# A change to a kernel

A Trainium2 kernel in Tile. Each change is traced through the code before it is run; then its result is given, and at the end why.

## The inputs

From the reference program:

~~~python
D_MODEL = 1024
BATCH = 1
SEQ = 256
DEPTH = 1
CHUNK = 64
Q_BLOCK = 128
MIX_WIDTH = D_MODEL
HG_WIDTH = MIX_WIDTH // 2
HG_HEADS = 4
HG_DK = HG_WIDTH // HG_HEADS
FOX_WIDTH = MIX_WIDTH - HG_WIDTH
FOX_HEADS = 8
FOX_DH = FOX_WIDTH // FOX_HEADS
IN_COLS = 4 * HG_WIDTH + 3 * FOX_WIDTH + FOX_HEADS
N_EXPERT_GROUPS = 4
EXPERTS_PER_GROUP = 4
N_EXPERTS = N_EXPERT_GROUPS * EXPERTS_PER_GROUP
TOP_K = 2
EXPERT_HIDDEN = D_MODEL // 2
NORM_EPS = 1e-6
NEG_INF = -1e30
DEPTH_2 = 2
RMS_EPS = 1e-6
D_FF = 2816
SSD_WIDTH = D_MODEL
SSD_HEADDIM = 64
SSD_HEADS = SSD_WIDTH // SSD_HEADDIM
SSD_GROUPS = 2
SSD_HPG = SSD_HEADS // SSD_GROUPS
SSD_STATE = 128
SSD_CONV = 5
SSD_CHUNK = 128
SSD_XBC = SSD_WIDTH + 2 * SSD_GROUPS * SSD_STATE
MLA_HEADS = 8
MLA_Q_LORA = D_MODEL // 4
MLA_KV_LORA = D_MODEL // 8
MLA_NOPE = 64
MLA_ROPE = 32
MLA_QK = MLA_NOPE + MLA_ROPE
MLA_V = 64
MLA_WIDTH = MLA_HEADS * MLA_V
ROPE_BASE = 10000.0
ATTN_BLOCK = 128
CONV_WIDTH = D_MODEL // 2
CONV_K = 3
def setup_inputs(seed=0):
    out = dict(first_inputs(seed))
    for name, value in second_inputs(seed + 1).items():
        if name != "x":
            out[name + "_2"] = value
    return out
def setup_inputs(seed=0):
    import zlib
    import numpy as np
    out = dict(_drawn_inputs(seed))
    spreads = {}
    factors = {'hg_norm': 2.831,
     'b_expert': 3.204,
     'mla_q_norm_2': 2.732,
     'mla_k_head_norm_2': 2.678,
     'b_group': 3.161}
    for name, (base, spread) in spreads.items():
        noise = np.random.default_rng([zlib.crc32(name.encode()), seed]).standard_normal(out[name].shape)
        drawn = base * np.exp(spread * noise) if base else spread * noise
        out[name] = __import__('jax').numpy.asarray(drawn.astype(out[name].dtype))
    for name, factor in factors.items():
        out[name] = (out[name] * factor).astype(out[name].dtype)
    return out
~~~

## The kernel

This version passes the check below. Parts that the changes do not touch are left out, as marked.

~~~python
import math
from contextlib import ExitStack
import numpy as np
import concourse.bacc as bacc
import concourse.bass as bass
import concourse.tile as tile
from concourse import bass_utils, mybir
F32 = mybir.dt.float32
F32R = mybir.dt.float32r
BF16 = mybir.dt.bfloat16
I32 = mybir.dt.int32
AF = mybir.ActivationFunctionType
OP = mybir.AluOpType
AX = mybir.AxisListType
PSUM = bass.MemoryType.PSUM
P = 128
T = 256
TB = 2
D = 1024
KT = 8
CH = 2048
# ... lines 22 to 140 left out
def constants():
# ... lines 142 to 153 left out
    c["cf"] = np.concatenate([a for _, a in fc], axis=1).astype(np.float32)
# ... lines 155 to 160 left out
CF_OFF, CF_N = _offsets([("ident", 128), ("incl", 128), ("excl", 128), ("low", 128), ("lowi", 128),
                           ("esel", 16), ("w4", 4), ("half8", 32), ("iota", 128), ("inv", 16)])
# ... lines 163 to 168 left out
class Kern:
    def __init__(self, tc, ctx, io):
# ... lines 171 to 178 left out
        self.ps = ep(name="ps", bufs=1, space=PSUM)
# ... lines 180 to 187 left out
        self.turn, self.nmore, self.ready, self.slots, self.fine, self.first = 0, 0, [], [], False, None
        self.ident = self.cfs("ident")
# ... lines 190 to 200 left out
    def cfs(self, n):
        o, s = CF_OFF[n]
        return self.cf[:, o:o + s]
    def col(self, n, i=None):
        o, s = COL_OFF[n]
        return self.colt[:, o:o + s] if i is None else self.colt[:, o + i:o + i + 1]
# ... lines 207 to 209 left out
    def bank(self, tag="wk", bufs=None):
        return self.ps.tile([P, 512], F32, name=tag, tag=tag, bufs=bufs or 4)
    def load(self, ap, n=CH, sub=1024, eng=None):
        nc = self.nc
        w = Weights(sub)
        with self.tc.high_priority(offset=AHEAD):
            if self.ready:
                raw = self.ready.pop(0)
            else:
                raw = self.raw()
                for a in range(0, n, sub if self.fine else n):
                    s = slice(a, a + (sub if self.fine else n))
                    nc.sync.dma_start(raw[:, s], ap[:, s])
            for a in range(0, n, sub):
                hi = self.wp.tile([P, 1024], F32R, name="hi", tag="hi", bufs=5)
                lo = self.wp.tile([P, 1024], F32R, name="lo", tag="lo", bufs=5)
                s = slice(a, a + sub)
                nc.scalar.copy(hi[:, :sub], raw[:, s])
                (eng or nc.vector).tensor_tensor(lo[:, :sub], raw[:, s], hi[:, :sub].bitcast(F32), op=OP.subtract)
                w.hi.append(hi)
                w.lo.append(lo)
        return w
    def load_apart(self, ap):
# ... lines 233 to 237 left out
        for a in range(0, CH, 1024):
            s = slice(a, a + 1024)
            nc.scalar.copy(hi[:, s], raw[:, s])
# ... lines 241 to 286 left out
        self.both = (self.both if h else []) + [a[:, i].rearrange("p j t -> p (j t)") for i in range(4)]
        return [[a[:, i, j] for i in range(4)] for j in range(2)]
    def enter(self, h):
        gain = self.gains[0]
        if gain is None:
# ... lines 292 to 299 left out
        for k, ps in self.half_T(h):
# ... lines 301 to 320 left out
    def bcast(self, inv, pool=None):
        nc = self.nc
        ps = self.bank("acc")
# ... lines 324 to 327 left out
        nc.scalar.copy(o, ps[:, :T])
        return o
    def ffn(self, w, final=False):
        with self.tc.tile_pool(name="ffn", bufs=1) as fp:
            self._ffn(fp, self.io[w], final)
    def final_norm(self, fp):
        nc, rows = self.nc, self.io["rows"]
        row = fp.tile([P, D], F32, name="final")
# ... lines 336 to 343 left out
    def _ffn(self, fp, ap, final):
# ... lines 345 to 347 left out
        xh, xl = self.xT
        w, self.first = self.first or self.load(ap[0]), None
        first = [self.bank("acc") for _ in range(2)]
        for part in range(2):
            self.projW(first[part], w, part * 1024, 0, 4)
        self.enter(1)
        for part in range(2):
            self.projW(first[part], w, part * 1024, 4, 8)
        inv = self.final_norm(fp) if final else self.inv_rms()
        def hidden(banks):
            gu = fp.tile([P, 2, T], F32, name="gu", bufs=2)
            for part in range(2):
                nc.scalar.copy(gu[:, part], banks[part][:, T:])
                nc.vector.tensor_tensor(gu[:, part], banks[part][:, :T], gu[:, part], op=OP.add)
            nc.vector.tensor_tensor(gu, gu, invb.unsqueeze(1).to_broadcast([P, 2, T]), op=OP.mult)
            sg = fp.tile([P, T], F32, name="sg", bufs=2)
            nc.scalar.activation(sg, gu[:, 0], AF.Silu)
            h = fp.tile([P, T], F32, name="h", bufs=2)
            nc.vector.tensor_tensor(h, gu[:, 1], sg, op=OP.mult)
            hh = fp.tile([P, T], F32R, name="hh", bufs=4)
            hl = fp.tile([P, T], F32R, name="hl", bufs=4)
            nc.scalar.copy(hh, h)
            nc.vector.tensor_sub(hl, h, hh.bitcast(F32))
            return hh, hl
        def gate_up(j):
            w = self.load(ap[3 * (j // 2) + j % 2])
            ps = [self.bank() for _ in range(2)]
            for part in range(2):
                self.projW(ps[part], w, part * 1024)
            return ps
        def down(i, hs, acc):
            w = self.load(ap[3 * i + 2])
            for n in range(2):
                for t in range(TB):
                    ts = slice(t * P, (t + 1) * P)
                    if i == 10 and n == 1 and t == 1:
                        self.enter(0)
                    for j in range(2):
                        hh, hl = hs[j]
                        self.mm3(acc[t][n], hh[:, ts], hl[:, ts], *w(j * 1024 + n * 512, 512),
                                 i == 0 and j == 0, i == 10 and j == 1)
                    if i == 10:
                        self.add_to_X(t, n, acc[t][n], 0.5)
        ahead = 4 if final else 2
        ps = [first] + [gate_up(j) for j in range(1, ahead)]
        invb = self.bcast(inv)
        hs = [hidden(p) for p in ps]
        acc = None
        for j in range(2, 23):
            if ahead <= j < 22:
                hs.append(hidden(gate_up(j)))
            if j % 2 == 0:
                if acc is None:
                    acc = [[self.bank("acc") for _ in range(2)] for _ in range(TB)]
                down(j // 2 - 1, hs[:2], acc)
                hs = hs[2:]
    def block1(self):
        self.n512 = 6
        with self.tc.tile_pool(name="blk1", bufs=1) as mp:
            self._block1(mp)
    def projA(self, w_ap, xh, xl, tag="wk", between=None):
        ps = [self.bank(tag) for _ in range(TB)]
        for c in range(2):
            w = self.load(w_ap[c])
            for k in range(4):
                kk = c * 4 + k
                for t in range(TB):
                    ts = slice(t * P, (t + 1) * P)
                    self.mm3(ps[t], xh[kk][:, ts], xl[kk][:, ts], *w(k * 512, 512), kk == 0, kk == KT - 1)
                if k % 2 and between is not None:
                    between(c * 4 + k)
        return ps
    def _block1(self, mp):
        nc, io = self.nc, self.io
        win, wout = io["win"], io["wout"]
# ... lines 423 to 433 left out
        ps = self.projA(win[4:6], xh, xl, "acc", between)
# ... lines 435 to 443 left out
        iv2 = invb.unsqueeze(1).to_broadcast([P, 2, T])
# ... lines 445 to 473 left out
        for i in range(4):
            nc.vector.tensor_tensor_scan(b[:, i], self.ones.to_broadcast([P, T]), f[:, i], 0.0, op0=OP.mult, op1=OP.add)
# ... lines 476 to 482 left out
        H = dict(kT=kT, b=b, qT=qT, lev=lev, S=mp.tile([P, 4, TB, P], F32, name="S"),
                 SX=mp.tile([P, 4, P], F32, name="SX"))
# ... lines 485 to 487 left out
        fq = mp.tile([P, 4, T], F32, name="fq", tag="fq")
        fk = mp.tile([P, 4, T], F32, name="fk")
        fv = self.values65(mp)
        fo = mp.tile([P, TB, 8, 64], F32, name="fo")
        logits, turn, values = self.fox_steps(mp, fq, fk, fv, cum, fo)
        for c in range(2):
            for n, dst in ((0, fq), (1, fk)):
# ... lines 495 to 517 left out
        ps = self.projA(win[12:14], xh, xl, "acc", during_values)
# ... lines 519 to 521 left out
        ps = self.projA(win[6:8], xh, xl, "acc", during_gate)
        post = []
        gates = mp.tile([P, TB, 512], F32, name="hg", tag="fq")
# ... lines 525 to 531 left out
        self.slots = [s for h in range(2) for s in zip(*self.half_parts(h))]
        o = mp.tile([P, TB, 4, P], F32, name="ho", tag="hk")
        for t in range(TB):
            ps = self.bank()
            for h in range(4):
# ... lines 537 to 539 left out
                nc.tensor.matmul(r, H["S"][:, h, t], v[:, t, h * P:(h + 1) * P], start=t == 0, stop=True)
# ... lines 541 to 543 left out
        self.head_norm(mp, o, 4, P, post=post)
        acc = [[self.bank("acc") for _ in range(2)] for _ in range(TB)]
        ops = self.head_T(mp, fo, 8, 64, lambda i: self.col("fox_norm"))
        self.out_proj(acc, wout, 2, ops, True, False)
        ops = self.head_T(mp, o, 4, P, lambda i: hgn)
        def tail(n, t):
            self.add_to_X(t, n, acc[t][n], 1.0)
            self.moe_enter(n, t)
        self.out_proj(acc, wout, 0, ops, False, True, tail)
    def hgrn_diag(self, H):
        nc = self.nc
        diag = self.ident.unsqueeze(1).to_broadcast([P, 4, P])
        for hf in range(2):
# ... lines 557 to 561 left out
            nc.vector.tensor_tensor(H["S"][:, 2 * hf:2 * hf + 2].rearrange("p h t q -> p (h t) q"),
                                    ps.rearrange("p (a q) -> p a q", a=4), diag, op=OP.mult)
    def hgrn_levels(self, mp, H):
# ... lines 565 to 567 left out
        for li in range(8):
            ahead = self.hgrn_factors(mp, H, li + 1) if li < 7 else None
            yield
            self.hgrn_scores(H, li, C)
            C = ahead
# ... lines 573 to 587 left out
    def hgrn_scores(self, H, li, C):
        nc = self.nc
        S, SX, lev = H["S"], H["SX"], H["lev"]
        if li == 0:
# ... lines 592 to 594 left out
            nc.scalar.copy(SX.rearrange("p h q -> p (h q)"), ps)
            return
        mk = lev[:, (7 - li) * P:(8 - li) * P].unsqueeze(1).to_broadcast([P, 4, P])
        for hf in range(2):
# ... lines 599 to 603 left out
            nc.vector.copy_predicated(S[:, 2 * hf:2 * hf + 2].rearrange("p h t q -> p (h t) q"), mk,
                                      ps.rearrange("p (a q) -> p a q", a=4))
    def fox_cum(self, mp, xh, xl, invb):
# ... lines 607 to 610 left out
        nc.scalar.copy(fh, wf)
        nc.vector.tensor_sub(fl, wf, fh.bitcast(F32))
        ps = self.bank()
# ... lines 614 to 624 left out
    def fox_ln(self, rows):
# ... lines 626 to 629 left out
        nc.vector.tensor_tensor_scan(cum, self.ones[:8].to_broadcast([8, T]), x, 0.0, op0=OP.mult, op1=OP.add)
# ... lines 631 to 638 left out
    def fox_e(self, h, n):
        return self.esel[:, h:h + 1].to_broadcast([P, n])
    def fox_head(self, a, h):
        return a[64 * (h % 2):64 * (h % 2) + 64, h // 2]
    def fox_steps(self, mp, fq, fk, fv, cum, o):
        nc = self.nc
        e, hd = self.fox_e, self.fox_head
        units = [(1, 0, 0), (1, 1, 0), (1, 0, 2), (1, 1, 2), (0, 0, 0), (0, 1, 0)]
        st = {}
        def heads(u):
            t, par, j0 = units[u]
            return t, (t + 1) * P, [par + 2 * (j0 + j) for j in range(4 - 2 * t)]
        def logits(u):
            t, n, hs = heads(u)
            if u == 0:
                st["nh"] = self.split_rows(0, 8, cum[2], -1.0)
            ps = self.bank()
            for j, h in enumerate(hs):
                r = ps[:, j * n:(j + 1) * n]
                nc.tensor.matmul(r, hd(fq, h)[:, t * P:(t + 1) * P], hd(fk, h)[:, :n], start=True, stop=False)
                nc.tensor.matmul(r, e(h, P), st["nh"][:, :n], start=False, stop=False)
                nc.tensor.matmul(r[:, n - P:], self.identb, self.maskb[1], start=False, stop=True)
            p = st["p", u] = self.t512(mp, "p")
            self.softmax(mp, p, ps, len(hs), 1.0)
        def turn(u):
            p = st.pop(("p", u))
            ps = self.bank()
            for i in range(4):
                s = slice(i * P, (i + 1) * P)
                nc.tensor.transpose(ps[:, s], p[:, s], self.ident)
            pt = st["t", u] = self.t512(mp, "pt")
            self.evacuate(pt, ps, u % 2)
        def values(u):
            t, n, hs = heads(u)
            pt = st.pop(("t", u))
            ps = self.bank()
            nb = t + 1
            for j, h in enumerate(hs):
# ... lines 677 to 681 left out
            _, par, j0 = units[u]
            self.normalise_heads(mp, pair[:, j0:j0 + len(hs), par], ps, len(hs))
# ... lines 684 to 690 left out
    def raw(self, more=None):
        self.turn = (self.turn + 1) % (NRAW + self.nmore)
        if more if more is not None else self.turn < self.nmore:
# ... lines 694 to 701 left out
    def moe(self):
        with self.tc.tile_pool(name="moe", bufs=1) as mp:
            self._moe(mp)
    def whole(self, ap, last=False):
        self.wturn = (self.wturn + 1) % NWHOLE
        with self.tc.high_priority(offset=AHEAD):
# ... lines 708 to 712 left out
            for i, tag in enumerate(("hi", "lo")):
# ... lines 714 to 717 left out
    def moe_enter(self, n, t):
# ... lines 719 to 722 left out
        if t == 0:
            a = self.act.tile([P, 2, TB, 512], F32R, name=f"xt{n}", tag=f"x{n}")
# ... lines 725 to 750 left out
        with self.urgent():
            nc.scalar.copy(hi[:, t], x)
# ... lines 753 to 764 left out
        self.first = self.load_apart(ap[0])
# ... lines 766 to 776 left out
    def first_max(self, mp, name, p, n):
# ... lines 778 to 781 left out
        nc.vector.tensor_tensor(sc, p, m.to_broadcast([P, n, 4]), op=OP.is_equal)
        nc.vector.tensor_tensor(sc, sc, self.cfs("w4").unsqueeze(1).to_broadcast([P, n, 4]), op=OP.mult)
# ... lines 784 to 786 left out
        nc.vector.tensor_tensor(oh, sc, ms.to_broadcast([P, n, 4]), op=OP.is_equal)
        return m, oh
    def route(self, mp, inv):
# ... lines 790 to 793 left out
        ps = self.bank()
# ... lines 795 to 809 left out
        oh = o1[:, :, 0].unsqueeze(3).to_broadcast([P, TB, 4, 4])
# ... lines 811 to 827 left out
    def gates(self, mp, R):
# ... lines 829 to 846 left out
        iv = R["inv"].unsqueeze(2)
        nc.vector.tensor_tensor(den, den, iv.to_broadcast([P, TB, 4]), op=OP.mult)
# ... lines 849 to 854 left out
        for t in range(TB):
            wt = w[:, t].rearrange("p g e -> p (g e)").rearrange("p (i j) -> p i j", j=2)
            nc.vector.tensor_tensor(w[:, t], w[:, t], den[:, t].unsqueeze(2).to_broadcast([P, 4, 4]), op=OP.mult)
            nc.vector.tensor_copy(gt[:, t, :, 0:2], wt)
            nc.vector.tensor_copy(gt[:, t, :, 2:3], R["inv"][:, t:t + 1].unsqueeze(1).to_broadcast([P, 8, 1]))
        gp = mp.tile([P, TB, 8, 2, 3], F32R, name="gatep")
        nc.scalar.copy(gp[:, :, :, 0], gt)
        nc.vector.tensor_tensor(gp[:, :, :, 1], gt, gp[:, :, :, 0].bitcast(F32), op=OP.subtract)
        return gp
    def moe_pass(self, mp, R, p):
# ... lines 865 to 871 left out
        def start(g):
            G = groups[g] = dict(pm=mp.tile([P, TB, 4 * SLOTS], F32R, name="pm", bufs=2),
                                 x=mp.tile([P, KT, 4 * SLOTS], F32, name="xg", bufs=2),
                                 pt=mp.tile([P, 2, T], F32R, name="pT", bufs=2), y=[])
            with self.urgent():
                for t in range(TB):
                    nc.vector.tensor_tensor(G["pm"][:, t].rearrange("p (e s) -> p e s", e=4),
                                            self.cfs("iota")[:, :SLOTS].unsqueeze(1).to_broadcast([P, 4, SLOTS]),
# ... lines 880 to 893 left out
        def slots(g):
            G = groups[g]
# ... lines 896 to 900 left out
            gv = mp.tile([P, 2, 2, 3], F32, name="gsv", bufs=2)
            nc.vector.tensor_copy(gv.rearrange("p i a b -> p (i a b)"), ps[:, :12])
            for j in range(2):
                h = slice(64 * j, 64 * j + 64)
                nc.vector.tensor_tensor(gs[h, 2 * g:2 * g + 2, 0:1], gv[h, :, 0, j:j + 1], gv[h, :, 1, j:j + 1], op=OP.add)
            nc.vector.tensor_tensor(gs[:, 2 * g:2 * g + 2, 1:2], gv[:, :, 0, 2:3], gv[:, :, 1, 2:3], op=OP.add)
# ... lines 907 to 911 left out
            nc.scalar.copy(G["pt"].rearrange("p i t -> p (i t)"), ps)
        def two(out, x, c, wt, a, first, last):
            for j in range(2):
                h = slice(64 * j, 64 * j + 64)
                nc.tensor.matmul(out[h], x[:, c + 64 * j:c + 64 * j + 64], wt[j](a, 512), start=first, stop=last)
        def half(i, part, between=None):
            x = groups[i // 2]["x"]
            ps = self.bank()
            for c in range(2):
                wt = [self.whole(w[6 * (2 * i + j) + 2 * part + c], p or i == 7) for j in range(2)]
                for k in range(4):
                    if between is not None and k % 2 == 0:
                        between(4 * c + k)
                    two(ps, x[:, 4 * c + k], i % 2 * P, wt, k * 512, c == 0 and k == 0, c == 1 and k == 3)
# ... lines 926 to 933 left out
        def hidden_T(h):
# ... lines 935 to 938 left out
            with self.urgent():
                nc.scalar.copy(ht, ps)
            return ht
        def down(i, ht):
            G, acc = groups[i // 2], [self.bank("acc") for _ in range(2)]
            wt = [None, None]
            for n, c in ((0, 0), (0, 1), (1, 0), (1, 1)) if i == 7 else ((0, 0), (1, 0), (0, 1), (1, 1)):
                if wt[c] is None:
                    wt[c] = [self.whole(w[6 * (2 * i + j) + 4 + c], p or i == 7) for j in range(2)]
                for k in range(2):
                    two(acc[n], ht, (2 * c + k) * P, wt[c], k * 1024 + n * 512, c == 0 and k == 0, c == 1 and k == 1)
                if c == 1:
                    yh, yl = (mp.tile([P, 512], F32R, name=f"y{a}{i % 2}{n}") for a in "hl")
                    with self.urgent():
                        nc.scalar.copy(yh, acc[n])
                        nc.vector.tensor_sub(yl, acc[n], yh.bitcast(F32))
                    G["y"].append((n, i % 2, yh, yl))
        def place(g, n):
            G = groups[g]
            y = [a for a in G["y"] if a[0] == n]
            for t in range(TB):
                ps = self.bank()
                for q, (_, i, yh, yl) in enumerate(y):
# ... lines 962 to 969 left out
        for i in range(9):
# ... lines 971 to 986 left out
            if i:
                down(i - 1, ht)
        for n in range(2):
            place(3, n)
    def setup(self):
        nc, c = self.nc, self.const
        self.ones = c.tile([P, 1], F32, name="ones")
        nc.vector.memset(self.ones, 1.0)
        self.esel = c.tile([P, 16], F32R, name="esel")
        nc.vector.tensor_copy(self.esel, self.cfs("esel"))
        self.identb = c.tile([P, P], BF16, name="identb")
        nc.vector.tensor_copy(self.identb, self.ident)
# ... lines 999 to 1001 left out
        nc.vector.tensor_copy(self.exclb, self.cfs("excl"))
# ... lines 1003 to 1005 left out
        nc.vector.tensor_tensor(self.wr, self.col("wr").rearrange("p (k e) -> p k e", k=KT),
                                self.col("ffn_norm").unsqueeze(2).to_broadcast([P, KT, 20]), op=OP.mult)
        self.maskb = []
        for nm in ("low", "excl"):
            m = c.tile([P, P], BF16, name=f"mask_{nm}")
            nc.vector.tensor_scalar(m, self.cfs(nm), NEG, None, op0=OP.mult)
            self.maskb.append(m)
        self.rows48 = [self.zero_row(c, 0)]
    def zero_row(self, pool, i):
        z = pool.tile([P, T], F32R, name=f"rows{i}")
        self.nc.vector.tensor_scalar(z, self.ones.to_broadcast([P, T]), 0.0, None, op0=OP.mult)
        return z
    def split_rows(self, i, n, src, scale=1.0):
        nc = self.nc
        z = self.rows48[i]
        nc.scalar.activation(z[:n], src, AF.Copy, scale=scale)
        nc.vector.scalar_tensor_tensor(z[32:32 + n], src, scale, z[:n].bitcast(F32), op0=OP.mult, op1=OP.subtract)
        return z
    def mix_tables(self):
        nc = self.nc
        c = self.ctx.enter_context(self.tc.tile_pool(name="late", bufs=1))
        self.epair = c.tile([48, 16, 64], F32R, name="epair")
        nc.vector.tensor_copy(self.epair, self.cfs("esel")[:48].unsqueeze(2).to_broadcast([48, 16, 64]))
        self.rows48 += [self.zero_row(c, i) for i in range(1, 5)]
        posi = c.tile([P, TB], I32, name="posi")
        nc.scalar.dma_start(posi, self.io["pos"])
        posf = c.tile([P, TB], F32, name="posf")
        nc.vector.tensor_copy(posf, posi)
        ang = c.tile([P, 2, TB, 16], F32, name="ang")
        kk = c.tile([P, 2, TB, 16], F32, name="angk")
        for t in range(TB):
            nc.vector.tensor_scalar(ang[:, 1, t], self.cfs("inv"), posf[:, t:t + 1], None, op0=OP.mult)
        nc.vector.tensor_scalar(kk[:, 1], ang[:, 1], 1.0 / (2 * math.pi), None, op0=OP.mult)
        nc.vector.tensor_scalar(kk[:, 0], kk[:, 1], 0.25, None, op0=OP.add)
        nc.vector.tensor_copy(ang[:, 0], ang[:, 1])
# ... lines 1041 to 1057 left out
    def projW(self, ps, w, off, k0=0, k1=KT):
# ... lines 1059 to 1063 left out
    def projB2(self, ap, xh, xl, tag="acc", between=None):
        w = self.load(ap)
        ps = self.bank(tag)
        for j in range(2):
            self.projB(ps[:, j * T:(j + 1) * T], w, j * 1024, xh, xl)
            if between is not None:
# ... lines 1070 to 1072 left out
        return mp.tile([P, T], F32, name=name, tag="t256", bufs=6)
    def t512(self, mp, name):
        return mp.tile([P, 512], F32, name=name, tag="t512", bufs=self.n512)
    def mix(self, l):
        self.n512 = 6
        with self.tc.tile_pool(name=f"mix{l}", bufs=1) as mp:
            self._mix(l, mp)
    def _mix(self, l, mp):
        nc, io = self.nc, self.io
        win, wlat, wout = io[f"win2_{l}"], io[f"wlat_{l}"], io[f"wout2_{l}"]
        xh, xl = self.xT
        lat = mp.tile([P, TB, 448], F32, name="lat", tag="lat")
        lps = [self.bank("acc") for _ in range(TB)]
        for c in range(2):
            w = self.load(wlat[c], 4 * 448, 896)
            for k in range(4):
                for t in range(TB):
                    ts = slice(t * P, (t + 1) * P)
                    kk = c * 4 + k
                    self.mm3(lps[t][:, :448], xh[kk][:, ts], xl[kk][:, ts], *w(k * 448, 448), kk == 0, kk == KT - 1)
# ... lines 1093 to 1098 left out
        iv2 = invb.unsqueeze(1).to_broadcast([P, 2, T])
# ... lines 1100 to 1164 left out
        self.ssd_scan(l, mp, ssd, xs, zs, wout, mla, cv)
# ... lines 1166 to 1184 left out
    def conv3(self, l, mp, c, ps, cv):
# ... lines 1186 to 1188 left out
        nc.scalar.copy(sb, ps)
# ... lines 1190 to 1196 left out
                nc.vector.tensor_tensor(pp[:, 1:T + 1], o, cv["at"][i], op=OP.mult)
# ... lines 1198 to 1205 left out
                y = cv["y"][:, i]
                nc.vector.tensor_tensor(y, o, cv["at"][i], op=OP.mult)
    def conv_rms(self, mp, cv):
        nc = self.nc
        sel = self.cfs("half8").rearrange("p (i a) -> p i a", i=4)
        ps = self.bank()
        for c in range(2):
            sq = self.t512(mp, "cvsq").rearrange("p (a t) -> p a t", a=2)
            nc.scalar.activation(sq, cv["y"][:, 2 * c:2 * c + 2], AF.Square)
            for j in range(2):
                i = 2 * c + j
                nc.tensor.matmul(ps[:8, :T], sel[:, i], sq[:, j], start=i == 0, stop=i == 3)
        z = mp.tile([48, T], F32R, name="cvrow", tag="xp0")
        nc.vector.tensor_scalar(z, self.ones[:48].to_broadcast([48, T]), 0.0, None, op0=OP.mult)
        r = mp.tile([8, T], F32, name="cvr", tag="xp1")
        nc.vector.tensor_tensor(r, ps[:8, :T], cv["invb2"][:8], op=OP.mult)
        nc.vector.tensor_scalar(r, r, 1.0 / 64, EPS, op0=OP.mult, op1=OP.add)
        self.newton(r, r, self.t256(mp, "cvr1")[:8], self.t256(mp, "cvr2")[:8])
        nc.vector.tensor_tensor(r, r, cv["invb"][:8], op=OP.mult)
        nc.scalar.copy(z[:8], r)
        nc.vector.tensor_tensor(z[32:40], r, z[:8].bitcast(F32), op=OP.subtract)
        cv["row"] = z
    def conv_tile(self, l, mp, cv, i):
        nc = self.nc
        bp = self.bank()
        nc.tensor.matmul(bp[:, :T], self.epair[:, 2 * i:2 * i + 2].rearrange("p a q -> p (a q)"), cv["row"],
# ... lines 1232 to 1235 left out
        hh, hl = self.ring_parts(mp)
        nc.scalar.copy(hh, yn)
        nc.vector.tensor_sub(hl, yn, hh.bitcast(F32))
        return hh, hl
# ... lines 1240 to 1242 left out
        return (mp.tile([P, T], F32R, name="oh", tag="oh", bufs=4), mp.tile([P, T], F32R, name="ol", tag="ol", bufs=4))
    def out_tile(self, acc, wt, i, hh, hl, first, last, tail=None):
        for h in range(2):
            for t in range(TB):
                ts = slice(t * P, (t + 1) * P)
                self.mm3(acc[t][h], hh[:, ts], hl[:, ts], *wt(i * 1024 + h * 512, 512), first, last)
                if tail is not None:
                    tail(h, t)
    def out_proj(self, acc, w, c0, ops, first, last, tail=None):
        n = len(ops)
        for j in range(0, n, 2):
            wt = self.load(w[c0 + j // 2])
            if tail is not None and j == n - 2:
                for h in range(2):
                    for t in range(TB):
                        for i in range(2):
                            hh, hl = (a[:, t * P:(t + 1) * P] for a in ops[j + i])
                            self.mm3(acc[t][h], hh, hl, *wt(i * 1024 + h * 512, 512), False, i == 1)
                        tail(h, t)
                return
            for i in range(2):
                self.out_tile(acc, wt, i, *ops[j + i], first and j + i == 0, last and j + i == n - 1)
    def ssd_prepare(self, l, mp, lat):
# ... lines 1266 to 1269 left out
        nc.vector.tensor_tensor(raw, lat[:, :, 416:448], dtb.unsqueeze(1).to_broadcast([P, TB, 32]), op=OP.add)
# ... lines 1271 to 1278 left out
        nc.vector.tensor_tensor(nd, dt, ea.unsqueeze(1).to_broadcast([P, TB, 32]), op=OP.mult)
        tgt, src = [], []
        for d in range(2):
            rp = self.bank()
            tri = self.cfs(("incl", "lowi")[d])
            hd = slice(16 * d, 16 * d + 16)
            for t in range(TB):
                a, b = rp[:16, t * P:(t + 1) * P], rp[:16, T + t * P:T + (t + 1) * P]
                nc.tensor.matmul(a, nd[:, t, hd], tri, start=True, stop=True)
                nc.tensor.matmul(b, nd[:, t, hd], tri, start=True, stop=False)
                nc.tensor.matmul(b, ld[:, t, hd], self.ident, start=False, stop=True)
            tgt.append(self.split_rows(d, 16, rp[:16, :T], -1.0))
            src.append(self.split_rows(2 + d, 16, rp[:16, T:]))
        up = self.bank()
        nc.tensor.matmul(up[:, 0:16], self.cfs("low"), nd[:, 0, 0:16], start=True, stop=True)
        nc.tensor.matmul(up[:, 16:32], self.cfs("excl"), nd[:, 1, 16:32], start=True, stop=True)
        u = mp.tile([P, 32], F32, name="u")
        for d in range(2):
            hd = slice(16 * d, 16 * d + 16)
            nc.vector.scalar_tensor_tensor(u[:, hd], up[:, hd], -1.0, ld[:, d, hd], op0=OP.mult, op1=OP.add)
        nc.scalar.activation(u, u, AF.Exp)
        tx = self.rows48[4]
        for t in range(TB):
            nc.scalar.copy(tx[:48, t * P:(t + 1) * P], tgt[1 - t][:48, t * P:(t + 1) * P])
        return dict(tgt=tgt, src=src, u=u, tx=tx)
    def ssd_operands(self, mp, S, xs):
        nc = self.nc
        u = S["u"]
        xt = mp.tile([P, TB, 16, 64], F32, name="xt", tag="qT")
        xu = mp.tile([P, 2, 16, 64], F32, name="xu", tag="kT")
        cb = mp.tile([P, 2, 2, TB, P], F32, name="cb", tag="q")
        def group(g):
            ps = self.bank()
            for t in range(TB):
                nc.tensor.matmul(ps[:, t * T:(t + 1) * T], xs[:, 8 + g, t * P:(t + 1) * P], xs[:, 10 + g],
                                 start=True, stop=True)
            for t in range(TB):
                nc.scalar.copy(cb[:, g, 0, t], ps[:, t * T + t * P:t * T + t * P + P])
                nc.scalar.copy(cb[:, g, 1, t], ps[:, t * T + (1 - t) * P:t * T + (1 - t) * P + P])
            for t in range(TB):
                ps = self.bank()
                for i in range(4):
                    nc.tensor.transpose(ps[:, i * P:(i + 1) * P], xs[:, 4 * g + i, t * P:(t + 1) * P], self.ident)
                nc.scalar.copy(xt[:, t, 8 * g:8 * g + 8].rearrange("p h q -> p (h q)"), ps)
                nc.gpsimd.tensor_tensor(xu[:, t, 8 * g:8 * g + 8], xt[:, t, 8 * g:8 * g + 8],
                                        u[:, 16 * t + 8 * g:16 * t + 8 * g + 8].unsqueeze(2).to_broadcast([P, 8, 64]),
                                        op=OP.mult)
        S["xt"], S["xu"], S["cb"] = xt, xu, cb
        return [lambda g=g: group(g) for g in range(2)]
    def ssd_scan(self, l, mp, S, xs, zs, wout, mla, cv):
        nc = self.nc
        xt, xu, cb = S["xt"], S["xu"], S["cb"]
        inv = mp.tile([P, 2, TB], F32, name="ginv")
        ssq = mp.tile([P, 2, T], F32, name="ssq", tag="v65")
        slots = [s for h in range(2) for s in zip(*self.half_parts(h))]
        def decay(i):
            ms = []
            for d in range(2):
                tgt, src = S["tgt"][d], S["src"][d]
                gp = self.bank()
                gv = gp.rearrange("p (a t) -> p a t", a=2)
                nc.tensor.matmul(gp, self.identb, self.maskb[d].unsqueeze(1).to_broadcast([P, 4, P]),
                                 start=True, stop=False)
                for j in range(2):
                    e = self.esel[:48, 2 * i + j:2 * i + j + 1].to_broadcast([48, P])
                    nc.tensor.matmul(gv[:, j], e, tgt[:48], start=False, stop=False)
                e = self.esel[:48, 2 * i:2 * i + 2].unsqueeze(2).to_broadcast([48, 2, P])
                for t in range(TB):
                    ts = slice(t * P, (t + 1) * P)
                    nc.tensor.matmul(gv[:, :, ts], src[:48, ts], e, start=False, stop=t == 1)
                m = self.t512(mp, f"m{d}")
                nc.scalar.activation(m, gp, AF.Exp)
                ms.append(m)
            m = ms[0]
            nc.vector.tensor_tensor(m, m, ms[1], op=OP.add)
            mv = m.rearrange("p (a t) -> p a t", a=2)
            nc.vector.tensor_tensor(mv, mv, cb[:, i // 4, 0].rearrange("p b q -> p (b q)").unsqueeze(1).to_broadcast([P, 2, T]),
                                    op=OP.mult)
            return mv
        def outputs(i, mv):
            g = i // 4
            vp = self.bank()
            nc.tensor.matmul(vp[:, :T], self.epair[:, 2 * i:2 * i + 2].rearrange("p a q -> p (a q)"), S["tx"][:48],
                             start=True, stop=True)
            v = self.t256(mp, "v")
            nc.scalar.activation(v, vp[:, :T], AF.Exp)
            yp = self.bank()
            for d in range(2):
                s = slice(T + (1 - d) * P, T + (2 - d) * P)
                nc.tensor.matmul(yp[:, s], xu[:, d, 2 * i:2 * i + 2].rearrange("p a q -> p (a q)"),
                                 cb[:, g, 1, d], start=True, stop=True)
            for j in range(2):
                for t in range(TB):
                    ts = slice(t * P, (t + 1) * P)
                    nc.tensor.matmul(yp[64 * j:64 * j + 64, ts], xt[:, t, 2 * i + j], mv[:, j, ts],
# ... lines 1374 to 1376 left out
            nc.vector.scalar_tensor_tensor(y, xs[:, i], self.col(f"dsk{l}", i), yp[:, :T], op0=OP.mult, op1=OP.add)
            nc.vector.tensor_tensor(y, y, v, op=OP.add)
            nc.vector.scalar_tensor_tensor(y, y, 0.5, zs[:, i], op0=OP.mult, op1=OP.mult)
            hh, hl = slots[i]
            gn = self.col(f"ssd_norm{l}", i)
            nc.scalar.activation(hh, y, AF.Copy, scale=gn)
            nc.vector.scalar_tensor_tensor(hl, y, gn, hh.bitcast(F32), op0=OP.mult, op1=OP.subtract)
            if i % 4 == 0:
                nc.scalar.activation(ssq[:, g], y, AF.Square)
            else:
                sq = self.t256(mp, "sq")
                nc.scalar.activation(sq, y, AF.Square)
                (nc.vector if i % 4 == 3 else nc.gpsimd).tensor_tensor(ssq[:, g], sq, ssq[:, g], op=OP.add)
            return hh, hl
        def project(i, hh, hl):
            g = i // 4
            if i % 4 == 0:
                S["acc"] = [[self.bank("acc") for _ in range(2)] for _ in range(TB)]
            if i % 2 == 0:
                S["wt"] = self.load(wout[2 + i // 2], eng=nc.gpsimd)
            if i % 4 < 3:
                self.out_tile(S["acc"], S["wt"], i % 2, hh, hl, i % 4 == 0, False)
                return
            sp = self.bank()
            for t in range(TB):
                nc.tensor.matmul(sp[:, t:t + 1], ssq[:, g, t * P:(t + 1) * P], self.ones, start=True, stop=True)
            self.rsqrt(inv[:, g], sp[:, :TB], 1.0 / 512, TB)
            self.out_tile(S["acc"], S["wt"], 1, hh, hl, False, True,
                          lambda n, t: self.add_to_X(t, n, S["acc"][t][n], inv[:, g, t:t + 1]))
        def project_others(c, ops, n, tag):
            wt = self.load(wout[c + n], eng=nc.gpsimd)
            for t in range(TB):
                ps = self.bank(tag)
                if c and n == 1 and t == 1:
                    self.enter(0)
                for i in range(4):
                    hh, hl = (a[:, t * P:(t + 1) * P] for a in ops[i])
                    self.mm3(ps, hh, hl, *wt(i * 512, 512), i == 0, i == 3)
                self.add_to_X(t, n, ps, 1.0)
        mv, ops = {}, {}
        for i in range(10):
            if i < 8:
                mv[i] = decay(i)
            if i < 2:
                project_others(0, cv["ops"], i, "acc")
# ... lines 1422 to 1432 left out
    def rope(self, mp, dst, src, nh):
        nc = self.nc
        cs = [self.cs[:, j].unsqueeze(2).to_broadcast([P, TB, nh, 32]) for j in range(2)]
        a = self.t512(mp, "ropea")[:, :TB * nh * 32].rearrange("p (t h f) -> p t h f", t=TB, h=nh)
        b = self.t512(mp, "ropeb")[:, :TB * nh * 32].rearrange("p (t h f) -> p t h f", t=TB, h=nh)
        nc.vector.tensor_tensor(a, src, cs[0], op=OP.mult)
        nc.vector.tensor_tensor(b, src, cs[1], op=OP.mult)
# ... lines 1440 to 1456 left out
    def mla_project(self, l, mp, M):
# ... lines 1458 to 1461 left out
        for k in range(3):
# ... lines 1463 to 1466 left out
            hh, hl = self.parts(mp)
            nc.scalar.activation(hh, ps[:, :T], AF.Copy, scale=g)
            nc.vector.scalar_tensor_tensor(hl, ps[:, :T], g, hh.bitcast(F32), op0=OP.mult, op1=OP.subtract)
            lt.append((hh, hl))
# ... lines 1471 to 1473 left out
        hs = mp.tile([P, 2, 16], F32, name="hss")
        w = self.load(io[f"wuq_{l}"], 1536, 768)
        for t in range(TB):
            ts = slice(t * P, (t + 1) * P)
            for n in range(2):
                ps = self.bank()
                for kk in range(2):
                    self.mm3(ps[:, :384], lt[kk][0][:, ts], lt[kk][1][:, ts], *w(kk * 768 + n * 384, 384), kk == 0, kk == 1)
                pv = ps[:, :384].rearrange("p (h d) -> p h d", h=4)
                sq = self.t512(mp, "sqq")[:, :384].rearrange("p (h d) -> p h d", h=4)
                nc.scalar.activation(sq, pv, AF.Square)
                nc.vector.tensor_tensor(q[:, t, 4 * n:4 * n + 4], pv, qh.unsqueeze(1).to_broadcast([P, 4, 96]), op=OP.mult)
                nc.vector.tensor_reduce(hs[:, 0, 8 * t + 4 * n:8 * t + 4 * n + 4], sq, axis=AX.X, op=OP.add)
        w = self.load(io[f"wukv_{l}"], 1024)
        for t in range(TB):
            ts = slice(t * P, (t + 1) * P)
            for n in range(2):
                ps = self.bank()
                self.mm3(ps, lt[2][0][:, ts], lt[2][1][:, ts], *w(n * 512, 512), True, True)
                pv = ps.rearrange("p (h d) -> p h d", h=4)
                sq = self.t256(mp, "sqk").rearrange("p (h d) -> p h d", h=4)
                nc.scalar.activation(sq, pv[:, :, 0:64], AF.Square)
                nc.scalar.copy(self.v65(v, t)[:, 4 * n:4 * n + 4, 0:64], pv[:, :, 64:128])
                nc.vector.tensor_tensor(k[:, t, 4 * n:4 * n + 4, 0:64], pv[:, :, 0:64],
                                        kh[:, 0:64].unsqueeze(1).to_broadcast([P, 4, 64]), op=OP.mult)
                nc.vector.tensor_reduce(hs[:, 1, 8 * t + 4 * n:8 * t + 4 * n + 4], sq, axis=AX.X, op=OP.add)
        kp = mp.tile([P, TB, 1, 32], F32, name="kp")
        nc.vector.tensor_tensor(kp[:, :, 0], lat[:, :, 384:416],
                                kh[:, 64:96].unsqueeze(1).to_broadcast([P, TB, 32]), op=OP.mult)
        self.rope(mp, kp, kp, 1)
        M.update(q=q, k=k, v=v, hs=hs, kp=kp)
    def mla_heads(self, l, mp, M):
        nc = self.nc
        q, k, hs, kp, ss = M["q"], M["k"], M["hs"], M["kp"], M["ss"]
        inv = mp.tile([P, 2, 16], F32, name="hinv")
        nc.vector.tensor_tensor(hs[:, 1].rearrange("p (t h) -> p t h", t=TB), hs[:, 1].rearrange("p (t h) -> p t h", t=TB),
                                ss[:, 2].unsqueeze(2).to_broadcast([P, TB, 8]), op=OP.add)
        self.rsqrt(inv.rearrange("p a h -> p (a h)"), hs.rearrange("p a h -> p (a h)"), 1.0 / 96, 32)
        qv, kv = (a.rearrange("p t h d -> p (t h) d") for a in (q, k))
        nc.vector.tensor_tensor(qv, qv, inv[:, 0].unsqueeze(2).to_broadcast([P, 16, 96]), op=OP.mult)
        nc.gpsimd.tensor_tensor(kv[:, :, 0:64], kv[:, :, 0:64], inv[:, 1].unsqueeze(2).to_broadcast([P, 16, 64]), op=OP.mult)
        nc.vector.tensor_tensor(k[:, :, :, 64:96], kp.to_broadcast([P, TB, 8, 32]),
                                inv[:, 1].rearrange("p (t h) -> p t h", t=TB).unsqueeze(3).to_broadcast([P, TB, 8, 32]),
                                op=OP.mult)
        self.rope(mp, q[:, :, :, 64:96], q[:, :, :, 64:96], 8)
    def mla_steps(self, mp, M):
# ... lines 1520 to 1524 left out
        st = {}
        def heads(src, dst, t):
            for h0 in (0, 4):
                ps = self.bank()
                for h in range(4):
                    nc.tensor.transpose(ps[:96, h * P:(h + 1) * P], src[:, t, h0 + h], self.ident)
                self.evacuate(dst[:, h0:h0 + 4, t * P:(t + 1) * P], ps[:96].rearrange("p (h t) -> p h t", h=4), h0)
        def logits(u):
            t, h = u // 4, u % 4 * 2
            if u == 0:
                st["p"] = mp.tile([P, 3, 512], F32, name="pq", tag="q")
                st["o"] = mp.tile([P, 3, 512], F32, name="o", tag="k")
                st["l"] = mp.tile([P, 512], F32, name="pl", tag="lat")
                M["o"] = st["o"][:, 0:2].rearrange("p t (h d) -> p t h d", h=8)
# ... lines 1539 to 1542 left out
            self.softmax(mp, st["p"][:, u % 3], ps, 2, scale)
        def turn(u):
            ps = self.bank()
            for i in range(4):
                s = slice(i * P, (i + 1) * P)
                nc.tensor.transpose(ps[:, s], st["p"][:, u % 3, s], self.ident)
            st[u] = st["l"] if u % 2 else st["o"][:, 2]
            self.evacuate(st[u], ps, u % 2)
        def values(u):
            t, h = u // 4, u % 4 * 2
            pt = st.pop(u)
# ... lines 1554 to 1566 left out
    def evacuate(self, out, ps, vector):
        with self.urgent():
            if vector:
                self.nc.vector.tensor_copy(out, ps)
            else:
                self.nc.scalar.copy(out, ps)
# ... lines 1573 to 1581 left out
    def normalise_heads(self, mp, o, ps, n):
        nc = self.nc
        pv = ps[:, :n * 96].rearrange("p (h d) -> p h d", h=n)
        rs = mp.tile([P, 4, 1], F32, name="rs", bufs=2)[:, :n]
        nc.vector.reciprocal(rs, pv[:, :, 64:65])
        nc.vector.tensor_tensor(o, pv[:, :, 0:64], rs.to_broadcast([P, n, 64]), op=OP.mult)
    def head_norm(self, mp, o, nh, dh, ts=(0, 1), post=None):
        nc = self.nc
        w = nh * dh
        n = len(ts) * nh
        ss = mp.tile([P, 16], F32, name="oss", bufs=2)[:, :n]
        inv = mp.tile([P, 16], F32, name="oinv", bufs=2)[:, :n]
        for i, t in enumerate(ts):
            sq = self.t512(mp, "osq")[:, :w]
            nc.scalar.activation(sq, o[:, t].rearrange("p h d -> p (h d)"), AF.Square)
            nc.vector.tensor_reduce(ss[:, i * nh:(i + 1) * nh], sq.rearrange("p (h d) -> p h d", h=nh), axis=AX.X, op=OP.add)
        self.rsqrt(inv, ss, 1.0 / dh, n)
        for i, t in enumerate(ts):
            nc.vector.tensor_tensor(o[:, t], o[:, t], inv[:, i * nh:(i + 1) * nh].unsqueeze(2).to_broadcast([P, nh, dh]),
                                    op=OP.mult)
            if post is not None:
                of = o[:, t].rearrange("p h d -> p (h d)")
                nc.vector.tensor_tensor(of, of, post[t], op=OP.mult)
    def head_T(self, mp, o, nh, dh, gain):
        nc = self.nc
        w = nh * dh
        ops = []
        for i in range(w // P):
# ... lines 1610 to 1613 left out
            hh, hl = self.parts(mp)
            g = gain(i)
            nc.scalar.activation(hh, ps[:, :T], AF.Copy, scale=g)
# ... lines 1617 to 1643 left out
def build(arrs, phases=PHASES):
    nc = bacc.Bacc("TRN2", target_bir_lowering=False, num_devices=1)
    io = {n: nc.dram_tensor(f"in_{n}_dram", a.shape, mybir.dt.from_np(a.dtype), kind="ExternalInput").ap()
# ... lines 1647 to 1656 left out
~~~

## The check

Each version is built for the chip and then run in the instruction-level simulator with its race detector on. The run must end, and the outputs must be finite and agree with the reference within bounds. A version can fail by a data race, a semaphore race, a deadlock, NaN or inf, wrong values, a read of memory that it has not written, or a refusal by the build. The simulator fills memory that was never written with NaN and refuses most reads of bytes that still belong to an earlier tile. Tile gives a tile its slot at its first write; tiles of one tag take their slots in the order in which the code first writes them, while other ready work may be reordered; a deadlock over slots is found when the kernel is built.

## Change 1, to the kernel above

~~~diff
--- before.py
+++ after.py
@@ -357,8 +357,7 @@
         def hidden(banks):
             gu = fp.tile([P, 2, T], F32, name="gu", bufs=2)
             for part in range(2):
-                nc.scalar.copy(gu[:, part], banks[part][:, T:])
-                nc.vector.tensor_tensor(gu[:, part], banks[part][:, :T], gu[:, part], op=OP.add)
+                nc.vector.tensor_tensor(gu[:, part], banks[part][:, :T], banks[part][:, T:], op=OP.add)
             nc.vector.tensor_tensor(gu, gu, invb.unsqueeze(1).to_broadcast([P, 2, T]), op=OP.mult)
             sg = fp.tile([P, T], F32, name="sg", bufs=2)
             nc.scalar.activation(sg, gu[:, 0], AF.Silu)
~~~

### Trace

1. The diff has one hunk, in `hidden(banks)` inside `_ffn`. It removes `nc.scalar.copy(gu[:, part], banks[part][:, T:])` and the add that read `gu[:, part]` back from SBUF. It adds one VectorE `tensor_tensor` with output `gu[:, part]` (pool `ffn`, tag `gu`, bufs=2, [P, 2, T] F32) and inputs `banks[part][:, :T]` and `banks[part][:, T:]`. No tag, pool, buffer count or shape changes.

2. Shapes. `T = 256`, and a bank is `[P, 512]` F32. `[:, :T]` is columns 0 to 255 and `[:, T:]` is columns 256 to 511, each [128, 256]. The output `gu[:, part]` is [128, 256]. All three agree, and all are F32. Nothing runs out of bounds.

3. Who writes the bytes of both halves before the read? `projW(ps[part], w, part * 1024)` takes the whole bank. Its body is left out, but the old code read both halves after the same calls: the copy read `[:, T:]` and the add read `[:, :T]`. The set of PSUM bytes read is unchanged. For `first`, `projW` runs with k 0 to 4, then `self.enter(1)`, then k 4 to 8, and only later `hs = [hidden(p) for p in ps]` reads. The accumulation is complete by program order, and the dependency is recorded for the reader.

4. Where do the two tensor inputs live? `bank` returns `self.ps.tile([P, 512], F32, ...)`, and `self.ps` is `ep(name="ps", bufs=1, space=PSUM)`. `banks[part]` is one of those: `first = [self.bank("acc") for _ in range(2)]` for j = 0, and `ps = [self.bank() for _ in range(2)]` for j = 1 to 21. So both tensor inputs of the new instruction are in PSUM, and in the same bank. Is that legal for VectorE? The Trainium skill's PSUM page says a VectorE instruction may take at most one tensor input from PSUM; given two, trn2 reads the second as zeros with no error. The exceptions are pointer scalars and the two MATCH_VALUE_LOAD pairs; a [128, 256] operand of `tensor_tensor` is neither.

5. Do the printed lines ever give a `tensor_tensor` two PSUM inputs elsewhere? The add in the old `hidden` had PSUM plus SBUF `gu`. `nc.vector.tensor_tensor(r, ps[:8, :T], cv["invb2"][:8], op=OP.mult)` uses the row factor as its other input. `scalar_tensor_tensor(y, xs[:, i], ..., yp[:, :T], ...)` has one PSUM input. `normalise_heads` reads PSUM `pv` with `rs` from SBUF. The removed ScalarE copy is exactly what moved one half into SBUF so that the add had a single PSUM input. The new form is the first printed one that breaks the limit.

6. What follows if the instruction is built? By the chip's rule `gu[:, part]` would receive only columns 0 to 255, the first half. The two halves are added because `projW` evidently leaves partial products in each; the left-out body decides their sizes, so the size of that loss cannot be read off. If a checker of the build applies the operand limit, the kernel stops before any number exists. The PSUM page words the limit as silent on silicon and does not name a build check for it, so whether the refusal comes is not settled by that page.

7. Ordering of the rest. For j = 0 the two adds write `gu[:, 0]` and `gu[:, 1]`, then the in-place multiply by `invb` reads both on VectorE; Tile records that read-after-write. `sg` reads `gu[:, 0]` on ScalarE and `h` reads `gu[:, 1]`, each unchanged. The middle trip j = 10 and the last, j = 21, have the same order.

8. Slots. `gu` is now first written by VectorE rather than ScalarE, still once per `hidden` call, in the same program order, with bufs=2. Bank release: readers of each bank that `hidden` reads drop from two engines to one, so the release waits on fewer instructions. No wait cycle is added. Here one instruction on VectorE reads both halves, so no race question arises between these two reads. `ffn` runs the same code for `final` true and false, with `ahead` 4 or 2; neither changes the operands.

9. Weighing. Space, shapes, initialised bytes, slot order and races all close. One fault stands and is certain on every schedule: two PSUM tensor inputs to one VectorE `tensor_tensor`, met at the first `hidden` call. It is an operand combination that the hardware rules do not allow, and the legality of these operands is likely settled when the version is built, ahead of any simulated value. The forecast is a refusal by the build. Should no build check catch it, the remaining outcomes are wrong values, if the second input is modelled as zeros, or a pass, if the simulator simply adds both halves.

Verdict before the run: the build refuses it (chance of passing: 12 in 100).

### Result

The version was refused by the build.

~~~text
AssertionError: tensor_tensor: in0 and in1 cannot both be in PSUM; an instruction reads at most one non-scalar input from PSUM (copy one to SBUF first)
  line 1639, in body: getattr(k, ph[0])(*ph[1:])
  line 332, in ffn: self._ffn(fp, self.io[w], final)
  line 393, in _ffn: hs = [hidden(p) for p in ps]
  line 360, in hidden: nc.vector.tensor_tensor(gu[:, part], banks[part][:, :T], banks[part][:, T:], op=OP.add)
~~~

## Trying a fix

Step 4 found this fault: `in0`, `banks[part][:, :T]`, and `in1`, `banks[part][:, T:]`, are both in PSUM, and the message allows one non-scalar PSUM input. A repair can add both halves through one PSUM operand; `tensor_reduce` does so without restoring the ScalarE copy.

~~~diff
--- before.py
+++ after.py
@@ -358,5 +358,5 @@
             gu = fp.tile([P, 2, T], F32, name="gu", bufs=2)
             for part in range(2):
-                nc.vector.tensor_tensor(gu[:, part], banks[part][:, :T], banks[part][:, T:], op=OP.add)
+                nc.vector.tensor_reduce(gu[:, part], banks[part].rearrange("p (a t) -> p t a", a=2), axis=AX.X, op=OP.add)
             nc.vector.tensor_tensor(gu, gu, invb.unsqueeze(1).to_broadcast([P, 2, T]), op=OP.mult)
             sg = fp.tile([P, T], F32, name="sg", bufs=2)
~~~

The reduction has one PSUM input, viewed as [128, 256, 2], and its output is [128, 256]. Each result adds column t to column 256 + t, the same two F32 terms as before. Writer, reader and slot order stay as in the change, and no buffer is added. The remaining risk is that the build or the rearrangement refuses an innermost step of 256 elements; the printed reductions use contiguous rows. A pass is likely. Chance of passing: 90 in 100.

The patched version passed the check.

The run confirms that the patched version builds and keeps values and order within the check; it was not run on a chip. The patch cures the fault: `tensor_reduce` has one PSUM operand. It adds no ordering and gives up no part of the change, since one VectorE instruction still adds both halves without the ScalarE copy. The risk named for the step of 256 elements did not arise. Taking both halves through one operand is one repair and not the only one: the message also names copying one half to SBUF first, as the original code did. The printed lines show no other place to mend.

## Why change 1 failed

The deciding rule is the builder's operand limit: one non-scalar PSUM input per instruction. The Trainium skill's PSUM page gives the same limit for a VectorE instruction.

Before the change, `nc.scalar.copy(gu[:, part], banks[part][:, T:])` protected the add by moving the upper half to SBUF, which left it one PSUM input.

On a chip. The build refuses this version, so no program exists and nothing reaches a chip.

The trace in hindsight. The forecast was right. Step 4 decided it by placing both tensor inputs in PSUM and ruling out the scalar exception; step 5 identified the removed ScalarE copy as the protection.

Step 6 left open whether a build check exists. The message settles that it does, and removes the wrong-values and pass alternatives of step 9. Step 9 placed the fault at the first `hidden` call, and the call chain fits. Step 3 rested partly on the left-out body of `projW`, and step 6 guessed from it that the halves hold partial products; neither bears on the refusal. The trace named no second fault, and the patched version's pass showed none.

To carry over. When a change alters the inputs of a VectorE instruction, for example by removing a PSUM-to-SBUF copy, check the memory of each input: at most one non-scalar input may be in PSUM. Two halves of one bank passed as separate inputs count as two; one view over both halves counts as one.
